# A change to a kernel

A Trainium2 kernel in raw Bass. Each change is traced through the code before it is run; then its result is given, and at the end why.

## The inputs

From the reference program:

~~~python
D_MODEL = 1024
BATCH = 1
SEQ = 512
DEPTH = 2
CHUNK = 64
Q_BLOCK = 128
A_WIDTH = D_MODEL // 2
CONV_WIDTH = 31
B_WIDTH = D_MODEL // 2
LRU_BLOCKS = 8
LRU_BLOCK_DIM = B_WIDTH // LRU_BLOCKS
LRU_CONV_WIDTH = 4
LRU_C = 8.0
IN_WIDTH = 2 * A_WIDTH + 2 * B_WIDTH
DIFF_HEADS = D_MODEL // 128
DIFF_HEAD_DIM = 64
DIFF_V_DIM = 2 * DIFF_HEAD_DIM
QK_WIDTH = DIFF_HEADS * 2 * DIFF_HEAD_DIM
V_WIDTH = DIFF_HEADS * DIFF_V_DIM
ROPE_THETA = 10000.0
D_FF = ((8 * D_MODEL // 3 + 255) // 256) * 256
LN_EPS = 1e-5
DN_ALPHA = (2 * DEPTH) ** 0.25
DN_BETA = (8 * DEPTH) ** -0.25
N_EVEN = (DEPTH + 1) // 2
N_ODD = DEPTH // 2
NEG_INF = -1e30
HEAD_DIM = 64
H_SB = 4
H_FOX = 4
H_MLA = 4
H_DIL = 4
N_HEADS_OUT = H_SB + H_FOX + H_MLA + H_DIL
D_MIX = N_HEADS_OUT * HEAD_DIM
MLA_Q_LORA = 256
MLA_KV_LORA = 128
MLA_NOPE = 64
MLA_ROPE = 32
MLA_V = HEAD_DIM
DIL_BRANCHES = ((128, 1), (512, 4), (2048, 16))
N_BR = len(DIL_BRANCHES)
N_SB = 3 * H_SB * HEAD_DIM
N_GROUPS = 4
TOP_K = 2
def setup_inputs(seed=0):
    out = dict(first_inputs(seed))
    for name, value in second_inputs(seed + 1).items():
        if name != "x":
            out[name + "_2"] = value
    return out
def setup_inputs(seed=0):
    import zlib
    import numpy as np
    out = dict(_drawn_inputs(seed))
    spreads = {}
    factors = {'even_b_in': 3.58,
     'even_conv_b': 4.077,
     'even_cnorm_g': 5.371,
     'even_cnorm_b': 6.999,
     'even_lru_conv_b': 3.647,
     'even_b_a': 42.303,
     'even_b_x': 33.098,
     'odd_subln_g': 5.683,
     'b_forget_2': 8.0,
     'g_cq_2': 8.0,
     'g_ckv_2': 5.064,
     'g_head_2': 3.994,
     'b_group_2': 23.966,
     'b_expert_2': 8.0}
    for name, (base, spread) in spreads.items():
        noise = np.random.default_rng([zlib.crc32(name.encode()), seed]).standard_normal(out[name].shape)
        drawn = base * np.exp(spread * noise) if base else spread * noise
        out[name] = __import__('jax').numpy.asarray(drawn.astype(out[name].dtype))
    for name, factor in factors.items():
        out[name] = (out[name] * factor).astype(out[name].dtype)
    return out
~~~

## The kernel

This version passes the check below. Parts that the changes do not touch are left out, as marked.

~~~python
from contextlib import ExitStack, contextmanager
from dataclasses import dataclass, field
import numpy as np
import concourse.bass as bass
from concourse import mybir
F32 = mybir.dt.float32
F32R = mybir.dt.float32r
U32 = mybir.dt.uint32
I32 = mybir.dt.int32
ALU = mybir.AluOpType
ACT = mybir.ActivationFunctionType
AX = mybir.AxisListType
P = 128
T = 512
D = 1024
DT = D // P
QB = T // P
# ... lines 18 to 29 left out
EXPERTS = 16
GROUPS = 4
ET = 4
RING = 4
SLOT = D
LAST = RING
# ... lines 36 to 47 left out
QUAD = P // 4
M_WIDE, M_BAND, M_SMALL, M_TRI, M_CHUNK, M_STRICT, M_ID = 0, 128, 384, 544, 800, 1056, 1184
M_COLS = 1312
# ... lines 51 to 65 stand in the diff
V_HEADS = 24
KNOPE, VMLA, LAT_COLS = 8 * ROPE1, 8 * ROPE1 + 256, 8 * ROPE1 + 512
SCORE_BANKS, AUX_BANK, O_BANK = 4, 6, 7
EARLY = 4
# ... lines 70 to 104 left out
    at, out = 0, {}
# ... lines 106 to 111 left out
class Counts:
    def __init__(self, eng):
        self.eng, self.n, self.turns = eng, {}, []
# ... lines 115 to 120 left out
    def add(self, event, k=1):
        self.n[event] = self.n.get(event, 0) + k
    @contextmanager
    def loop(self, turns, per):
        before = dict(self.n)
# ... lines 126 to 186 left out
    table = {"diff": M_CHUNK, "sb": M_STRICT}.get(kind, M_TRI)
# ... lines 188 to 190 left out
        turns = [upper(qb, c) if sub == 0 else lower(qb, c) for qb, c in rows]
# ... lines 192 to 198 left out
    wide, band, middle, end = dilated_columns(qb)
# ... lines 200 to 208 left out
def stage_of(kinds, jobs, ropes, scores, before):
# ... lines 210 to 214 left out
        s.m0 = before.m0 + sum(u.kind in ("diff", "sb") for u in before.units)
# ... lines 216 to 231 left out
        for bank in unit.banks:
# ... lines 233 to 236 left out
        unit.act, unit.dve, unit.first = (turned + 1) // 2, turned // 2, turned - sum(bool(b.turns) for b in unit.banks)
# ... lines 238 to 240 left out
    at = (0, 0)
    for h, head in enumerate(s.heads):
        at = max((scores[head.last] + 1, 1), (value_step(s, head) + 1, 1), (at[0] + at[1], 1 - at[1]))
# ... lines 244 to 247 left out
    first = EARLY * len(s.heads) // DT - 1
# ... lines 249 to 264 left out
def value_step(s, head):
# ... lines 266 to 269 left out
    first = {"dil": V_DIL + 8 + head.who - head.who % 2, "fox": V_FOX + 2 * head.who, "sb": V_SB + 2 * head.who}[head.kind]
    return next(t for t, (what, i) in enumerate(s.jobs) if what == "v" and i[0] == first)
def build(nc, a, out):
    es = ExitStack()
    xs_d = nc.dram_tensor("xs_d", (QB, P, D), F32).ap()
    ys_d = nc.dram_tensor("ys_d", (BLOCKS + 1, BLOCK, D), F32).ap()
    kept_d = nc.dram_tensor("kept_d", (QB, P, D), F32).ap()
    xs_all, ys_all = (t.rearrange("b p d -> (b p) d") for t in (xs_d, ys_d))
    with es:
        def sb(name, *shape, dt=F32):
            return es.enter_context(nc.sbuf_tensor("sb_" + name, list(shape), dt))
        def sem(name):
            return es.enter_context(nc.semaphore(name))
# ... lines 283 to 285 left out
        consts = sb("consts", P, C_COLS)
        p1 = sb("p1", P, NP1)
        p2 = sb("p2", P, LAYERS2 * NP2)
        moments = sb("moments", P, QB, 16)
# ... lines 290 to 296 stand in the diff
            "arena", [P, front + 2560 + 1280 + 512 + 1024 + (BIG + 12 + DT) * T + 2 * D], F32))
        base = nc.sbuf_base - 4 * arena.shape[1]
        def at(name, offset, *shape, dt=F32):
            return nc.alloc_sbuf_tensor_at("at_" + name, list(shape), dt, offset=base + 4 * offset)
# ... lines 301 to 343 left out
        after = at("after", gate_at, P, 2, T + 1)
# ... lines 345 to 361 left out
        raw = at("raw", 0, P, RAW, CHUNK)
        e_hi = at("e_hi", split_at, P, SPLIT, CHUNK, dt=F32R)
        e_lo = at("e_lo", split_at + SPLIT * CHUNK, P, SPLIT, CHUNK, dt=F32R)
        back = at("back", split_at + 4 * D, P, QB, 2, D)
        x_at = split_at + 2 * SPLIT * CHUNK
# ... lines 367 to 373 stand in the diff
        zeros = at("zeros", o_at + 3328, P, 256)
# ... lines 375 to 386 stand in the diff
        rec = shared[:, :, :].rearrange("p a t -> p (a t)")[:, 0:AT * 520].rearrange("p (j t) -> p j t", t=520)
        gates_w = at("gates_w", front, P, 2 * AT, P)
# ... lines 389 to 403 left out
        ps = es.enter_context(nc.psum_tensor("ps", [P, 8, T], F32))
# ... lines 405 to 486 left out
        hot_done = sem("hot_done")
        source_full = sem("source_full")
        xt_full = sem("xt_full")
# ... lines 490 to 496 stand in the diff
        turned_dve = sem("turned_dve")
        gb_in = sem("gb_in")
        x_ready = sem("x_ready")
        out_ready = sem("out_ready")
        raw_full = [sem(f"raw_full{b}") for b in range(RAW)]
# ... lines 502 to 507 stand in the diff
        xs_halved = sem("xs_halved")
        silu_done = sem("silu_done")
        eh_done = sem("eh_done")
        eh_turned = sem("eh_turned")
        eh_rounded = sem("eh_rounded")
        eh_halved = sem("eh_halved")
        y_out = sem("y_out")
        y_kept = sem("y_kept")
# ... lines 516 to 521 left out
        def settle(e):
            e.sem_inc(settled, 1)
        def load_tiles(e, c, groups, srcs, width):
            with c.loop(groups, {"group": 1}) as i:
                for b in range(RING):
                    e.wait_ge(slot_split[b], c.of("group", 1, 1))
                    src = srcs(i, b)
                    e.dma_start(ring[:, b, 0:width], src).then_inc(w_full[b], 16)
# ... lines 530 to 533 left out
        def split_dve(e, c, width, b, ahead):
            e.wait_ge(hi_done[b], c.of("group", 1, 1 + ahead))
            e.tensor_tensor(w_lo[:, b % 2, 0:width], ring[:, b, 0:width], w_hi[:, b % 2, 0:width].bitcast(F32),
                            ALU.subtract).then_inc(slot_split[b], 1)
        def take_tiles(e, c, groups, split, width, take, start=True, end=True, loop=True):
# ... lines 539 to 550 left out
            turns = groups - 1 if end else groups
# ... lines 552 to 559 left out
        def hidden_tiles(e, c, split, take, down, between=None):
# ... lines 561 to 629 left out
        def hidden_dve(e, c, b, j, hi, lo, gate=None):
# ... lines 631 to 1376 left out
            def turn(u):
                unit = units[u]
                if unit.kind in ("diff", "sb"):
                    e.wait_ge(mixed, s.m0 + sum(w.kind in ("diff", "sb") for w in units[:u + 1]))
                else:
                    e.wait_ge(exped, s.u0 + u + 1)
                if unit.kind == "dil":
                    slot, n = unit.banks[0].slot, QUAD * (unit.qb + 1)
                    wide, band, middle, end = dilated_columns(unit.qb)
                    blocks = [(at_, P) for at_ in range(band, middle, P)] + [(wide, n), (middle, n)]
                    for j, (at_, cols) in enumerate(blocks):
                        m = e.transpose(ps[0:cols, slot, quarter(j)], prob[:, slot, at_:at_ + cols], ident)
                    m.then_inc(turned_p, 1)
                    return
                for _, bank in turn_banks(unit):
                    for col, n, first, step, back in bank.turns:
                        for j in range(n):
                            at_ = col + (n - 1 - j if back else j) * P
                            m = e.transpose(ps[:, bank.slot, col + j * P:col + (j + 1) * P],
                                            prob[:, bank.slot, at_:at_ + P], ident)
                    m.then_inc(turned_p, 1)
# ... lines 1398 to 1449 left out
            def chunk(t, q):
                if q == 0:
                    e.wait_ge(slot_split[t], out_base + 2)
                    ready(t)
                return row_pass(e, SQUARE, spare_out, oh, t, q)
# ... lines 1455 to 1479 left out
            def first(base):
                pieces = [(0, 0), (0, 1), (0, 2), (1, 0), (1, 1), (1, 2)]
                for h in s.tail:
                    product(h)
                    chunk(*pieces.pop(0))
                e.wait_ge(evicted, s.j0 + len(s.jobs))
                while len(pieces) > 1:
                    chunk(*pieces.pop(0))
                turn_late(EARLY)
                turn_late(EARLY + 1)
                chunk(*pieces.pop(0))
                turn_late(EARLY + 2)
                turn_late(EARLY + 3)
                e.wait_ge(act_split, halves + 2 * DT)
                for t in range(2):
                    chunk(t, QB - 1).then_inc(tile_done[t], 1)
# ... lines 1496 to 1899 left out
        def out_act(e, c, s, gain):
# ... lines 1901 to 1907 left out
            else:
                head_roots(e, s, early, n, consts[:, C_EPS1:C_EPS1 + 1]).then_inc(root_done, 1)
# ... lines 1910 to 1922 left out
        def out_dve(e, c, s, gain):
            n, base, early = len(s.heads), c.of("group"), per_tile(s) * EARLY
# ... lines 1925 to 1941 left out
            for b in range(RING):
                e.sem_inc(bank_free[b], 2)
            c.add("halves", DT)
            c.add("group", 2)
        RG, RE, RPAD, RMAX, RIDX, RSEL, RV, RW = 0, 4, 24, 32, 40, 44, 48, 64
        ROH, RBOTH, RPLACE = 0, 32, 48
        def route_dve(e, c, l):
# ... lines 1949 to 1968 left out
            e.tensor_copy(route[:, :, RIDX:RIDX + 1], picks[:, :, 0:1]).then_inc(route_in, 1)
# ... lines 1970 to 1984 left out
            for q in range(QB):
                e.max_index(picks[:, q, :], route[:, q, RMAX:RMAX + 8], route[:, q, RE:RE + EXPERTS])
            e.tensor_tensor(route[:, :, RW:RW + 1], route[:, :, RMAX + 1:RMAX + 2], route[:, :, RMAX:RMAX + 1],
                            ALU.subtract).then_inc(route_in, 1)
# ... lines 1989 to 1999 stand in the diff
            e.drain()
            e.tensor_tensor(both, hot[0], hot[1], ALU.add).then_inc(hot_in, 1)
            e.wait_ge(rank_full, l + 1)
# ... lines 2003 to 2036 stand in the diff
            e.drain()
# ... lines 2038 to 2061 stand in the diff
                e.tensor_reduce(route[:, q, RW + 2:RW + 3], route[:, q, RV:RV + GROUPS], AX.X, ALU.add)
            e.tensor_scalar(route[:, :, RW + 3:RW + 4], route[:, :, RW:RW + 1], 1.0, None, ALU.add)
# ... lines 2064 to 2069 left out
        def route_act(e, c, l):
            e.wait_ge(route_in, c.of("routes", 2, 1))
            e.activation(route[:, :, RV:RV + GROUPS], route[:, :, RV:RV + GROUPS], ACT.Exp).then_inc(route_exp, 1)
            e.wait_ge(route_in, c.of("routes", 2, 2))
            e.activation(route[:, :, RW:RW + 1], route[:, :, RW:RW + 1], ACT.Exp).then_inc(route_exp, 1)
            c.add("routes")
        def logits_pe(e, l, q):
            e.wait_ge(turned_act, QB * l + q + 1)
            e.wait_ge(turned_dve, QB * (4 + 2 * l) + q + 1)
            for k in range(DT):
                at_ = l * NP2 + COL2["router"] + 20 * k
# ... lines 2081 to 2099 left out
        def tokens_act(e, l):
            for n in range(2 * QB):
                e.wait_ge(xt_full, l * (2 * QB) + n + 1)
                e.copy(x_tok[:, n // 2, T * (n % 2):T * (n % 2) + T], ps[:, 2 + n % 6, :]).then_inc(xt_out, 1)
        def rank_pe(e, c, l):
            e.wait_ge(hot_in, c.of("routes", 1, 1))
            c.add("routes")
            both = [places[:, 0:n, RBOTH:RBOTH + EXPERTS] for n in range(QB + 2)]
            e.matmul(ps[:, 1, 0:(QB + 1) * EXPERTS], consts[:, C_PRE:C_PRE + P], both[QB + 1], start=True, stop=False)
            for n in range(QB, 0, -1):
                m = e.matmul(ps[:, 1, (QB + 1 - n) * EXPERTS:(QB + 1) * EXPERTS], ones, both[n], start=False, stop=n == 1)
# ... lines 2111 to 2248 stand in the diff
                e.wait_ge(xs_rounded, l * 2 * (BLOCKS + 1) + 2 * b + half + 1)
                part = slice(4 * half, 4 * half + 4)
                e.tensor_tensor(xs_lo[:, part, :].rearrange("p a t -> p (a t)"), ps[:, 4 + half, :],
                                xs_hi[:, part, :].rearrange("p a t -> p (a t)").bitcast(F32), ALU.subtract)\
                    .then_inc(xs_halved, 1)
            def gated(b):
                e.wait_ge(silu_done, l * BLOCKS + b + 1)
                e.tensor_tensor(eh[:, :], eh[:, :], ps[:, 1, :], ALU.mult).then_inc(eh_done, 1)
            def eh_halve(b):
                e.wait_ge(eh_rounded, l * BLOCKS + b + 1)
# ... lines 2259 to 2319 stand in the diff
            settle(e)
            gather(0)
            e.wait_ge(turned, l * 2 * (BLOCKS + 1) + 2)
            settle(e)
            gather(1)
            for b in range(BLOCKS - 1):
                e.wait_ge(turned, (l * (BLOCKS + 1) + b) * 2 + 4)
                settle(e)
# ... lines 2328 to 2338 stand in the diff
                for n in range(2):
                    e.indirect_dma_start(back[:, q, n, :], None, ys_all,
# ... lines 2341 to 2393 left out
        def combine_pe(e, c, l):
            e.wait_ge(y_out, (l + 1) * (BLOCKS + 1))
# ... lines 2396 to 2401 left out
        def _(e):
            c = Counts(e)
            def load(dst, src, s):
                e.dma_start(dst, src).then_inc(s, 16)
# ... lines 2406 to 2437 left out
            attend_sp(e, c, stages[0])
            out_sp(e, c, stages[0], a["w_out1"])
# ... lines 2440 to 2446 stand in the diff
                settle(e)
                experts_sp(e, l)
# ... lines 2449 to 2454 left out
        def _(e):
            c = Counts(e)
# ... lines 2457 to 2463 stand in the diff
                mul_tiles(e, c, FT // 2, high)
                seen = 2 + c.of("hidden")
# ... lines 2466 to 2468 left out
                def first(base):
                    for t in range(2):
                        e.wait_ge(slot_split[t], base + 2)
                        if t == 0:
                            ready(0)
                        for q in (2, 3, 0, 1):
                            if t == 0 and q == 0:
                                for b in range(RING):
                                    e.wait_ge(bank_free[b], base + 1)
                            m = row_pass(e, DOWN, spare_ffn, (h_hi, h_lo), t, q)
                        m.then_inc(tile_done[t], 1)
# ... lines 2480 to 2575 left out
        def _(e):
# ... lines 2577 to 2581 left out
            e.dma_start(ys_d[0].rearrange("p (a t) -> p a t", t=256), blanks).then_inc(y_kept, 16)
            e.wait_ge(y_kept, 16)
            e.sem_inc(blank, 1)
# ... lines 2585 to 2593 left out
def constants():
    q, k = np.arange(P)[:, None], np.arange(P)[None, :]
    masks = np.zeros((P, M_COLS), np.float32)
    lane = np.arange(P)
# ... lines 2598 to 2608 left out
    consts = np.zeros((P, C_COLS), np.float32)
    consts[:, C_ID:C_ID + P] = np.eye(P)
    consts[:, C_ONE:C_ONE + P] = 1.0
    consts[:, C_EPS2], consts[:, C_EPS1] = RMS_EPS, LN_EPS
# ... lines 2613 to 2623 stand in the diff
        inv = np.float32(10000.0) ** (-np.arange(half, dtype=np.float32) / np.float32(half))
        ang = np.arange(T, dtype=np.float32)[None, :] * inv.astype(np.float32)[:, None]
# ... lines 2626 to 2651 left out
    return np.ascontiguousarray(np.concatenate(parts, axis=1))
def lay_out(i):
    g = {k: np.asarray(v) for k, v in i.items()}
    masks, consts, tabs = constants()
# ... lines 2656 to 2665 left out
    lane = np.arange(P)
# ... lines 2667 to 2676 left out
    at = {"sb": 0, "fox": 768, "f": 1536, "cq": 1540, "ckv": 1796, "kr": 1924, "dil": 1956}
# ... lines 2678 to 2689 left out
    w_lat = np.concatenate([g["w_uq_2"].reshape(LAYERS2, 2, P, 4 * ROPE1).transpose(0, 2, 1, 3).reshape(LAYERS2, P, -1),
                            ukv[:, :, :, 0, :].reshape(LAYERS2, P, 256), ukv[:, :, :, 1, :].reshape(LAYERS2, P, 256)],
                           axis=2)
# ... lines 2693 to 2727 left out
~~~

## The check

Each version is built for the chip and then run in the instruction-level simulator with its race detector on. The run must end, and the outputs must be finite and agree with the reference within bounds. A version can fail by a data race, a semaphore race, a deadlock, NaN or inf, wrong values, a read of memory that it has not written, or a refusal by the build. The simulator fills memory that was never written with NaN and refuses most reads of bytes that still belong to an earlier tile.

## Change 1, to the kernel above

~~~diff
--- before.py
+++ after.py
@@ -51,15 +51,18 @@
 C_ID, C_ONE, C_HEAD, C_LAT = 0, 128, 256, 304
 C_EPS2, C_EPS1 = C_HEAD + 46, C_HEAD + 47
 C_IOTA = 312
-C_PRE, C_FIRST, C_OVER = 328, 456, 472
-BLOCK = 128
-SPILLS = 7
-BLOCKS = EXPERTS + SPILLS
+C_PRE = 328
+BLOCK, PART = 128, 64
+PAIRS, WHOLE = 7, 9
+BLOCKS = PAIRS + WHOLE
+ORDER = [6, 0, 5, 1, 4, 2, 3] + list(range(PAIRS, BLOCKS))
 CHUNK = 2048
 RAW, SPLIT = 6, 3
-MARKS = BLOCKS + BLOCKS % 2
-C_BLOCK = C_OVER + SPILLS * EXPERTS
-C_SLOT = C_BLOCK + MARKS + 1
+WEIGHTED = 12 * PAIRS + 6 * WHOLE
+FED, STEPS = 6 * PAIRS, 6 * WHOLE
+SWITCH = 8 + 12 * (PAIRS - 1)
+C_BLOCK = C_PRE + P
+C_SLOT = C_BLOCK + BLOCKS + 1
 C_TOKEN = C_SLOT + BLOCK
 C_COLS = C_TOKEN + 2 * QB
 V_DIL, V_SB, V_FOX, V_MLA = 0, 12, 16, 20
@@ -290,7 +293,7 @@
         small = sb("small", P, 40)
         route = sb("route", P, QB, 96)
         slots = sb("slots", P, QB, 2, dt=U32)
-        spill = sb("spill", P, 8, dt=I32)
+        experts = sb("experts", P, 2, 2 * PAIRS + WHOLE, dt=I32)
         source = sb("source", P, BLOCKS, dt=U32)
         front = 8 * SLOT
         arena = es.enter_context(nc.sbuf_tensor(
@@ -367,7 +370,9 @@
         xs = at("xs", x_at, P, D)
         xs_hi = at("xs_hi", x_at + D, P, DT, BLOCK, dt=F32R)
         xs_lo = at("xs_lo", x_at + 2 * D, P, DT, BLOCK, dt=F32R)
+        xs_full = at("xs_full", x_at + D, P, DT, BLOCK)
         eh = at("eh", x_at + 3 * D, P, T)
+        eh_full = at("eh_full", x_at + 3 * D + T, P, ET, BLOCK)
         eh_hi = at("eh_hi", x_at + 3 * D + T, P, ET, BLOCK, dt=F32R)
         eh_lo = at("eh_lo", x_at + 3 * D + 2 * T, P, ET, BLOCK, dt=F32R)
         ey = at("ey", x_at + 3 * D + 3 * T, P, D)
@@ -375,12 +380,12 @@
         x_feat = at("x_feat", x_at + 4 * D + 3 * T, P, DT, T)
         rest_at = x_at + 8 * D + 3 * T
         hot_slot = at("hot_slot", x_at, P, 2 * QB, BLOCK, dt=F32R)
-        hot_block = at("hot_block", x_at + D, P, 2 * QB, MARKS, dt=F32R)
-        divided = at("divided", x_at + D + 256, P, 3, 2 * QB)
-        hot_flat = at("hot_flat", x_at + D + 512, P, 2 * QB, MARKS)
-        reached = at("reached", x_at + D + 768, P, 2 * QB, MARKS + 1)
+        hot_block = at("hot_block", x_at + D, P, 2 * QB, 2 * BLOCKS, dt=F32R)
+        divided = at("divided", x_at + D + 256, P, 4, 2 * QB)
+        hot_flat = at("hot_flat", x_at + D + 512, P, 2 * QB, BLOCKS)
+        reached = at("reached", x_at + D + 768, P, 2 * QB, BLOCKS + 1)
         places = at("places", rest_at, P, QB + 1, 64)
-        tally = at("tally", rest_at + 320, P, 192)
+        tally = at("tally", rest_at + 544, P, 512)
         picks = at("picks", rest_at + 512, P, QB, 8, dt=U32)
         sq = shared
         u_buf = o[:, :, :].rearrange("p a t -> p (a t)")[:, 0:AT * 544].rearrange("p (j t) -> p j t", t=544)
@@ -490,7 +495,7 @@
         xt_out = sem("xt_out")
         tok_kept = sem("tok_kept")
         x_scaled = sem("x_scaled")
-        spill_in = sem("spill_in")
+        experts_in = sem("experts_in")
         late_in = sem("late_in")
         prod_full = sem("prod_full")
         turned_act = sem("turned_act")
@@ -502,6 +507,7 @@
         rounded = sem("rounded")
         halved = sem("halved")
         used = sem("used")
+        fed = sem("fed")
         xs_in = sem("xs_in")
         turned = sem("turned")
         xs_rounded = sem("xs_rounded")
@@ -1989,11 +1995,12 @@
             e.drain()
             e.tensor_copy(route[:, :, RIDX:RIDX + 2], picks[:, :, 0:2])
             e.drain()
+            e.tensor_scalar(divided[:, 3, :].rearrange("p (q n) -> p q n", n=2), route[:, :, RIDX:RIDX + 2],
+                            -float(EXPERTS), None, ALU.add)
             place2 = divided[:, 2, :].rearrange("p (q n) -> p q n", n=2)
             hot = [places[:, 0:QB, ROH + EXPERTS * n:ROH + EXPERTS * (n + 1)] for n in range(2)]
             both, place = places[:, 0:QB, RBOTH:RBOTH + EXPERTS], places[:, 0:QB, RPLACE:RPLACE + EXPERTS]
             wide = [P, QB, EXPERTS]
-            first = consts[:, C_FIRST:C_FIRST + EXPERTS]
             for n in range(2):
                 e.tensor_tensor(hot[n], iota.unsqueeze(1).to_broadcast(wide),
                                 route[:, :, RIDX + n:RIDX + n + 1].to_broadcast(wide), ALU.is_equal)
@@ -2003,34 +2010,54 @@
             settle(e)
             rank = ps[:, 1, 0:QB * EXPERTS].rearrange("p (q n) -> p q n", n=EXPERTS)
             count = ps[:, 1, QB * EXPERTS:(QB + 1) * EXPERTS]
-            over, ends, shift = tally[:, 16:32], tally[:, 32:48], tally[:, 48:64]
-            e.tensor_scalar(over, count, float(BLOCK), None, ALU.is_gt)
-            e.tensor_scalar(place, rank, float(BLOCK), None, ALU.is_ge)
-            e.drain()
-            e.scalar_tensor_tensor(over, count, 2.0 * BLOCK, over, ALU.is_gt, ALU.add)
-            e.drain()
-            e.scalar_tensor_tensor(over, count, 3.0 * BLOCK, over, ALU.is_gt, ALU.add)
-            e.drain()
-            e.tensor_tensor_scan(ends, over, over, 0.0, ALU.add, ALU.bypass)
-            e.drain()
-            e.tensor_tensor(shift, ends, over, ALU.subtract)
-            later = tally[:, 64:64 + SPILLS * EXPERTS].rearrange("p (j n) -> p j n", n=EXPERTS)
-            e.tensor_tensor(later, ends.unsqueeze(1).to_broadcast([P, SPILLS, EXPERTS]),
-                            consts[:, C_OVER:C_OVER + SPILLS * EXPERTS].rearrange("p (j n) -> p j n", n=EXPERTS),
-                            ALU.is_le)
-            e.drain()
-            e.scalar_tensor_tensor(shift, shift, float(BLOCK), first, ALU.mult, ALU.subtract)
-            e.tensor_reduce(tally[:, 176:176 + SPILLS], later, AX.X, ALU.add)
-            e.drain()
-            e.tensor_scalar(shift, shift, float(BLOCK * (EXPERTS - 1)), None, ALU.add)
-            e.tensor_scalar(spill[:, 0:SPILLS], tally[:, 176:176 + SPILLS], float(EXPERTS - 1), None, ALU.min)\
-                .then_inc(spill_in, 1)
-            e.drain()
-            e.tensor_tensor(place, place, shift.unsqueeze(1).to_broadcast(wide), ALU.mult)
-            e.drain()
-            e.tensor_tensor(place, place, rank, ALU.add)
-            e.drain()
-            e.tensor_tensor(place, place, first.unsqueeze(1).to_broadcast(wide), ALU.add)
+            past = tally[:, 0:64].rearrange("p (n j) -> p n j", j=4)
+            kinds, upto = tally[:, 64:112], tally[:, 112:160]
+            fulls, bigs, smalls = (kinds[:, EXPERTS * n:EXPERTS * (n + 1)] for n in range(3))
+            rest, turn_, early, wide_, rank_, home, whole_, jump, edge, table = (
+                tally[:, 160 + EXPERTS * n:176 + EXPERTS * n] for n in range(10))
+            spread = tally[:, 320:321]
+            steps_ = consts[:, C_BLOCK + 1:C_BLOCK + 5]
+            e.tensor_tensor(past, count.unsqueeze(2).to_broadcast([P, EXPERTS, 4]),
+                            steps_.unsqueeze(1).to_broadcast([P, EXPERTS, 4]), ALU.is_ge)
+            e.drain()
+            e.tensor_reduce(fulls, past, AX.X, ALU.add)
+            e.drain()
+            e.scalar_tensor_tensor(rest, fulls, -float(BLOCK), count, ALU.mult, ALU.add)
+            e.tensor_scalar(edge, fulls, float(BLOCK), None, ALU.mult)
+            e.drain()
+            e.tensor_scalar(bigs, rest, float(PART), None, ALU.is_gt)
+            e.drain()
+            e.scalar_tensor_tensor(smalls, rest, 0.0, bigs, ALU.is_gt, ALU.subtract)
+            e.drain()
+            e.tensor_tensor_scan(upto, kinds, kinds, 0.0, ALU.add, ALU.bypass)
+            e.drain()
+            e.scalar_tensor_tensor(turn_, smalls, float(PART), upto[:, EXPERTS:2 * EXPERTS], ALU.mult, ALU.add)
+            e.tensor_scalar(spread, upto[:, 2 * EXPERTS - 1:2 * EXPERTS], -float(WHOLE), 0.0, ALU.add, ALU.max)
+            e.tensor_tensor(whole_, upto[:, 0:EXPERTS], fulls, ALU.subtract)
+            e.drain()
+            e.tensor_tensor(turn_, turn_, upto[:, 2 * EXPERTS:3 * EXPERTS], ALU.min)
+            e.tensor_scalar(whole_, whole_, float(BLOCK), float(BLOCK * PAIRS), ALU.mult, ALU.add)
+            e.drain()
+            e.tensor_scalar(early, turn_, float(WHOLE), None, ALU.is_le)
+            e.tensor_scalar(rank_, turn_, -float(WHOLE + 1), None, ALU.add)
+            e.drain()
+            e.tensor_tensor(wide_, early, bigs, ALU.max)
+            e.tensor_scalar(early, early, float(BLOCK * BLOCKS), None, ALU.mult)
+            e.drain()
+            e.scalar_tensor_tensor(wide_, rank_, spread, wide_, ALU.subtract, ALU.mult)
+            e.drain()
+            e.scalar_tensor_tensor(home, rank_, spread, wide_, ALU.add, ALU.add)
+            e.drain()
+            e.scalar_tensor_tensor(home, home, float(PART), early, ALU.mult, ALU.add)
+            e.tensor_tensor(table, edge, whole_, ALU.add)
+            e.tensor_tensor(place, rank, edge.unsqueeze(1).to_broadcast(wide), ALU.is_ge)
+            e.drain()
+            e.tensor_tensor(jump, home, table, ALU.subtract)
+            e.drain()
+            e.tensor_tensor(place, place, jump.unsqueeze(1).to_broadcast(wide), ALU.mult)
+            e.tensor_tensor(both, rank, whole_.unsqueeze(1).to_broadcast(wide), ALU.add)
+            e.drain()
+            e.tensor_tensor(place, place, both, ALU.add)
             e.drain()
             for n in range(2):
                 e.tensor_tensor(hot[n], hot[n], place, ALU.mult)
@@ -2038,24 +2065,30 @@
             for n in range(2):
                 e.tensor_reduce(place2[:, :, n:n + 1], hot[n], AX.X, ALU.add)
             e.drain()
-            flat = [P, 2 * QB, MARKS]
+            flat = [P, 2 * QB, BLOCKS]
             rest, passed = (divided[:, n, :] for n in range(2))
             e.tensor_scalar(slots[:, :, :], place2, float(BLOCK), None, ALU.add).then_inc(slots_in, 1)
-            e.tensor_tensor(reached[:, :, :], divided[:, 2, :].unsqueeze(2).to_broadcast([P, 2 * QB, MARKS + 1]),
-                            consts[:, C_BLOCK:C_BLOCK + MARKS + 1].unsqueeze(1).to_broadcast([P, 2 * QB, MARKS + 1]),
+            e.tensor_tensor(reached[:, :, :], divided[:, 2, :].unsqueeze(2).to_broadcast([P, 2 * QB, BLOCKS + 1]),
+                            consts[:, C_BLOCK:C_BLOCK + BLOCKS + 1].unsqueeze(1).to_broadcast([P, 2 * QB, BLOCKS + 1]),
                             ALU.is_ge)
             e.drain()
             e.tensor_reduce(passed, reached[:, :, :], AX.X, ALU.add)
-            e.tensor_tensor(hot_flat[:, :, :], reached[:, :, 0:MARKS], reached[:, :, 1:MARKS + 1], ALU.subtract)
+            e.tensor_tensor(hot_flat[:, :, :], reached[:, :, 0:BLOCKS], reached[:, :, 1:BLOCKS + 1], ALU.subtract)
             e.drain()
             e.scalar_tensor_tensor(rest, passed, -float(BLOCK), divided[:, 2, :], ALU.mult, ALU.add)
-            e.tensor_tensor(hot_block[:, :, :], hot_flat[:, :, :],
+            e.tensor_tensor(hot_block[:, :, 0:BLOCKS], hot_flat[:, :, :],
                             consts[:, C_TOKEN:C_TOKEN + 2 * QB].unsqueeze(2).to_broadcast(flat), ALU.mult)
+            e.tensor_tensor(hot_block[:, :, BLOCKS:2 * BLOCKS], hot_flat[:, :, :],
+                            divided[:, 3, :].unsqueeze(2).to_broadcast(flat), ALU.mult)
             e.drain()
             e.tensor_tensor(hot_slot[:, :, :], consts[:, C_SLOT:C_SLOT + BLOCK].unsqueeze(1).to_broadcast([P, 2 * QB, BLOCK]),
-                            rest.unsqueeze(2).to_broadcast([P, 2 * QB, BLOCK]), ALU.is_equal)                .then_inc(hot_done, 1)
+                            rest.unsqueeze(2).to_broadcast([P, 2 * QB, BLOCK]), ALU.is_equal).then_inc(hot_done, 1)
             e.wait_ge(source_full, l + 1)
+            settle(e)
             e.tensor_copy(source[:, :], ps[:, 1, 128:128 + BLOCKS]).then_inc(source_in, 1)
+            chosen = ps[:, 1, 128 + BLOCKS:128 + 2 * BLOCKS]
+            e.tensor_scalar(experts[:, 0, 0:BLOCKS], chosen, float(EXPERTS), float(EXPERTS - 1), ALU.add, ALU.min)
+            e.tensor_scalar(experts[:, 1, 0:BLOCKS], chosen, float(EXPERTS), None, ALU.add).then_inc(experts_in, 1)
             e.wait_ge(route_exp, c.of("routes", 2, 2))
             c.add("routes")
             for q in range(QB):
@@ -2111,138 +2144,192 @@
             m.then_inc(rank_full, 1)
             e.wait_ge(hot_done, l + 1)
             for n in range(2 * QB):
-                m = e.matmul(ps[:, 1, 128:128 + MARKS], hot_slot[:, n, :], hot_block[:, n, :], start=n == 0,
+                m = e.matmul(ps[:, 1, 128:128 + 2 * BLOCKS], hot_slot[:, n, :], hot_block[:, n, :], start=n == 0,
                              stop=n == 2 * QB - 1)
             m.then_inc(source_full, 1)
-        STEPS = 6 * BLOCKS
         HALF = [slice(512 * n, 512 * n + 512) for n in range(4)]
+        def chunk_in(l, n, i=0):
+            return i * 32 + 16 * (l * (WEIGHTED // RAW + 1) + n // RAW + 2)
+        def chunk_of(m):
+            return SWITCH + m if m < 4 else SWITCH + 4 + m
         def experts_pe(e, l):
             def turn(b, half):
                 for j in range(4):
                     k = 4 * half + j
                     m = e.transpose(ps[:, 4 + half, j * P:(j + 1) * P], xs[:, k * P:(k + 1) * P], ident)
                 m.then_inc(turned, 1)
-            def first(n, slot, pair):
-                e.wait_ge(halved, l * STEPS + n + 1 + RAW)
+            def fresh(n, i, lhs, bank0, pair, last):
+                a_, b_ = n % RAW, (n + 1) % RAW
+                e.wait_ge(raw_full[a_], chunk_in(l, n, i))
+                e.wait_ge(raw_full[b_], chunk_in(l, n, i))
+                settle(e)
                 for j in range(2):
                     k = 2 * pair + j
-                    for lhs, rhs in ((xs_hi, e_hi), (xs_hi, e_lo), (xs_lo, e_hi)):
-                        for bank in range(2):
-                            m = e.matmul(ps[:, bank, :], lhs[:, k, :], rhs[:, slot, HALF[2 * j + bank]],
-                                         start=k == 0 and lhs is xs_hi and rhs is e_hi,
-                                         stop=k == DT - 1 and lhs is xs_lo)
-                m.then_inc(used, 1)
-                return m
-            def second(n, slot, pair):
-                e.wait_ge(halved, l * STEPS + n + 1 + RAW)
+                    for bank in range(2):
+                        for part, slot in ((0, a_), (1, b_)):
+                            lanes = slice(PART * part, PART * part + PART)
+                            m = e.matmul(ps[lanes, bank0 + bank, :], lhs[:, k, lanes], raw[:, slot, HALF[2 * j + bank]],
+                                         start=k == 0, stop=k == last)
+                m.then_inc(fed, 1)
+            def rounded_(m_, slot, hi, lo, bank0, pair, last):
+                e.wait_ge(halved, l * STEPS + m_ + 1)
                 for j in range(2):
                     k = 2 * pair + j
-                    for lhs, rhs in ((eh_hi, e_hi), (eh_hi, e_lo), (eh_lo, e_hi)):
+                    for lhs, rhs in ((hi, e_hi), (hi, e_lo), (lo, e_hi)):
                         for bank in range(2):
-                            m = e.matmul(ps[:, 2 + bank, :], lhs[:, k, :], rhs[:, slot, HALF[2 * j + bank]],
-                                         start=k == 0 and lhs is eh_hi and rhs is e_hi,
-                                         stop=k == ET - 1 and lhs is eh_lo)
+                            m = e.matmul(ps[:, bank0 + bank, :], lhs[:, k, :], rhs[:, slot, HALF[2 * j + bank]],
+                                         start=k == 0 and lhs is hi and rhs is e_hi, stop=k == last and lhs is lo)
                 m.then_inc(used, 1)
-            def firsts(n, b, between):
+            def pair_firsts(n, i, b, between):
                 e.wait_ge(eh_done, l * BLOCKS + b)
                 settle(e)
                 for pair in range(4):
                     if pair % 2 == 0:
-                        e.wait_ge(xs_halved, l * 2 * (BLOCKS + 1) + 2 * b + pair // 2 + 1)
+                        e.wait_ge(xs_rounded, l * 2 * (BLOCKS + 1) + 2 * b + pair // 2 + 1)
                         settle(e)
-                    first(n + pair, (n + pair) % SPLIT if isinstance(n, int) else (1 + pair) % SPLIT, pair)
+                    fresh(n + 2 * pair, i, xs_full, 0, pair, DT - 1)
+                    between(pair)
+            def whole_firsts(m_, slot, b, between):
+                e.wait_ge(eh_done, l * BLOCKS + b)
+                settle(e)
+                for pair in range(4):
+                    if pair % 2 == 0:
+                        e.wait_ge(xs_halved, l * 2 * (WHOLE + 1) + 2 * (b - PAIRS) + pair // 2 + 1)
+                        settle(e)
+                    rounded_(m_ + pair, (slot + pair) % SPLIT, xs_hi, xs_lo, 0, pair, DT - 1)
                     between(pair)
             def eh_turn(b):
                 e.wait_ge(eh_done, l * BLOCKS + b + 1)
                 for j in range(ET):
                     m = e.transpose(ps[:, 6, j * P:(j + 1) * P], eh[:, j * P:(j + 1) * P], ident)
                 m.then_inc(eh_turned, 1)
-            def seconds(n, b, slot):
-                e.wait_ge(eh_halved, l * BLOCKS + b + 1)
+            def pair_seconds(n, i, b):
+                e.wait_ge(eh_rounded, l * BLOCKS + b + 1)
                 settle(e)
                 e.wait_ge(y_out, l * (BLOCKS + 1) + b + 1)
                 settle(e)
                 for pair in range(2):
-                    second(n + pair, (slot + pair) % SPLIT, pair)
-            e.wait_ge(xs_in, l * 16 * (BLOCKS + 1) + 16)
-            settle(e)
-            turn(0, 0)
-            turn(0, 1)
-            def early(pair):
+                    fresh(n + 2 * pair, i, eh_full, 2, pair, ET - 1)
+            def whole_seconds(m_, slot, b):
+                e.wait_ge(eh_halved, l * WHOLE + b - PAIRS + 1)
+                settle(e)
+                e.wait_ge(y_out, l * (BLOCKS + 1) + b + 1)
+                settle(e)
+                for pair in range(2):
+                    rounded_(m_ + pair, (slot + pair) % SPLIT, eh_hi, eh_lo, 2, pair, ET - 1)
+            def begin(pair):
                 if pair == 1:
                     e.wait_ge(xs_in, l * 16 * (BLOCKS + 1) + 32)
                     settle(e)
                     turn(1, 0)
                 if pair == 3:
                     turn(1, 1)
-            firsts(0, 0, early)
-            with e.Fori(0, BLOCKS - 1) as i:
+            def around(b):
                 def inside(pair):
                     if pair == 0:
-                        eh_turn(i)
+                        eh_turn(b)
                     if pair == 1:
-                        e.wait_ge(xs_in, (l * (BLOCKS + 1) + i) * 16 + 48)
+                        e.wait_ge(xs_in, (l * (BLOCKS + 1) + b) * 16 + 48)
                         settle(e)
-                        turn(i + 2, 0)
+                        turn(b + 2, 0)
                     if pair == 3:
-                        turn(i + 2, 1)
-                firsts(i * 6 + 4, i + 1, inside)
-                seconds(i * 6 + 8, i, 8 % SPLIT)
+                        turn(b + 2, 1)
+                return inside
+            e.wait_ge(xs_in, l * 16 * (BLOCKS + 1) + 16)
+            settle(e)
+            turn(0, 0)
+            turn(0, 1)
+            pair_firsts(0, 0, 0, begin)
+            with e.Fori(0, PAIRS - 1) as i:
+                pair_firsts(8, i, i + 1, around(i))
+                pair_seconds(16, i, i)
+            whole_firsts(0, 0, PAIRS, around(PAIRS - 1))
+            pair_seconds(SWITCH + 4, 0, PAIRS - 1)
+            with e.Fori(0, WHOLE - 1) as i:
+                whole_firsts(i * 6 + 4, 4, i + (PAIRS + 1), around(i + PAIRS))
+                whole_seconds(i * 6 + 8, 8, i + PAIRS)
             eh_turn(BLOCKS - 1)
-            seconds(STEPS - 2, BLOCKS - 1, (STEPS - 2) % SPLIT)
+            whole_seconds(STEPS - 2, STEPS - 2, BLOCKS - 1)
         def experts_act(e, l):
-            def round_(n, raw_slot, slot, turns):
-                e.wait_ge(raw_full[raw_slot], turns)
-                e.wait_ge(used, l * STEPS + n + 1)
+            def round_(m_, m0, turns):
+                raw_slot, slot = chunk_of(m0) % RAW, m0 % SPLIT
+                e.wait_ge(raw_full[raw_slot], turns + chunk_in(l, chunk_of(m0)))
+                e.wait_ge(used, l * STEPS + m_ + 1)
                 e.activation(e_hi[:, slot, :], raw[:, raw_slot, :], ACT.Copy).then_inc(rounded, 1)
-            def xs_round(b, half):
+            def xs_take(b, half, to):
                 e.wait_ge(turned, l * 2 * (BLOCKS + 1) + 2 * b + half + 1)
-                e.copy(xs_hi[:, 4 * half:4 * half + 4, :].rearrange("p a t -> p (a t)"), ps[:, 4 + half, :])\
+                e.copy(to[:, 4 * half:4 * half + 4, :].rearrange("p a t -> p (a t)"), ps[:, 4 + half, :])\
                     .then_inc(xs_rounded, 1)
-            def silu(last):
-                e.wait_ge(used, l * STEPS + last + 1 + SPLIT)
+            def silu():
                 e.activation(eh[:, :], ps[:, 0, :], ACT.Silu).then_inc(silu_done, 1)
-            def eh_round(b):
+            def eh_take(b, to):
                 e.wait_ge(eh_turned, l * BLOCKS + b + 1)
-                e.copy(eh_hi[:, :, :].rearrange("p a t -> p (a t)"), ps[:, 6, :]).then_inc(eh_rounded, 1)
-            def y_take(b, last):
-                e.wait_ge(used, l * STEPS + last + 1 + SPLIT)
+                e.copy(to[:, :, :].rearrange("p a t -> p (a t)"), ps[:, 6, :]).then_inc(eh_rounded, 1)
+            def y_take(b):
                 e.wait_ge(y_kept, (l * (BLOCKS + 1) + b + 2) * 16)
                 e.copy(ey[:, :], ps[:, 2:4, :].rearrange("p a t -> p (a t)")).then_inc(y_out, 1)
-            full = l * (STEPS // RAW) * 16
-            for n in range(2):
-                round_(n, n % RAW, n % SPLIT, full + 16 * (n // RAW + 1))
             e.wait_ge(tok_kept, (l + 1) * QB * 16)
+            xs_take(0, 0, xs_full)
+            xs_take(0, 1, xs_full)
             for q in range(QB):
                 e.activation(x_tok[:, q, :], x_tok[:, q, :], ACT.Copy, scale=ALPHA).then_inc(x_scaled, 1)
-            xs_round(0, 0)
-            xs_round(0, 1)
-            for j in range(4):
-                n = j + 2
-                round_(n, n % RAW, n % SPLIT, full + 16 * (n // RAW + 1))
-                if j == 2:
-                    xs_round(1, 0)
-            silu(3)
-            xs_round(1, 1)
-            with e.Fori(0, BLOCKS - 1) as i:
+            xs_take(1, 0, xs_full)
+            e.wait_ge(fed, l * FED + 4)
+            silu()
+            xs_take(1, 1, xs_full)
+            with e.Fori(0, PAIRS - 2) as i:
+                e.wait_ge(fed, i * 6 + (l * FED + 4))
+                y_take(i - 1)
+                eh_take(i, eh_full)
+                xs_take(i + 2, 0, xs_full)
+                e.wait_ge(fed, i * 6 + (l * FED + 8))
+                silu()
+                xs_take(i + 2, 1, xs_full)
+            last = PAIRS - 2
+            e.wait_ge(fed, l * FED + 6 * last + 4)
+            y_take(last - 1)
+            eh_take(last, eh_full)
+            xs_take(last + 2, 0, xs_hi)
+            e.wait_ge(fed, l * FED + 6 * last + 8)
+            silu()
+            xs_take(last + 2, 1, xs_hi)
+            for m_ in range(2):
+                round_(m_, m_, 0)
+            e.wait_ge(fed, l * FED + 6 * last + 10)
+            y_take(last)
+            round_(2, 2, 0)
+            eh_take(last + 1, eh_full)
+            round_(3, 3, 0)
+            xs_take(last + 3, 0, xs_hi)
+            e.wait_ge(used, l * STEPS + 4 + SPLIT)
+            silu()
+            xs_take(last + 3, 1, xs_hi)
+            for m_ in range(4, 6):
+                round_(m_, m_, 0)
+            with e.Fori(0, WHOLE - 1) as i:
                 for j in range(6):
-                    n = j + 6
-                    round_(i * 6 + n, n % RAW, n % SPLIT, i * 16 + (full + 16 * (n // RAW + 1)))
+                    round_(i * 6 + (6 + j), 6 + j, i * 16)
                     if j == 0:
-                        y_take(i - 1, i * 6 + 3)
+                        e.wait_ge(fed, (l + 1) * FED)
+                        e.wait_ge(used, i * 6 + (l * STEPS + 4 + SPLIT))
+                        y_take(i + (PAIRS - 1))
                     if j == 1:
-                        eh_round(i)
+                        eh_take(i + PAIRS, eh_hi)
                     if j == 2:
-                        xs_round(i + 2, 0)
+                        xs_take(i + (PAIRS + 2), 0, xs_hi)
                     if j == 3:
-                        silu(i * 6 + 7)
-                        xs_round(i + 2, 1)
-            y_take(BLOCKS - 2, STEPS - 3)
-            eh_round(BLOCKS - 1)
-            y_take(BLOCKS - 1, STEPS - 1)
+                        e.wait_ge(used, i * 6 + (l * STEPS + 8 + SPLIT))
+                        silu()
+                        xs_take(i + (PAIRS + 2), 1, xs_hi)
+            e.wait_ge(used, l * STEPS + STEPS - 2 + SPLIT)
+            y_take(BLOCKS - 2)
+            eh_take(BLOCKS - 1, eh_hi)
+            e.wait_ge(used, l * STEPS + STEPS + SPLIT)
+            y_take(BLOCKS - 1)
         def experts_dve(e, l):
-            def halve(n, raw_slot, slot):
-                e.wait_ge(rounded, l * STEPS + n + 1)
+            def halve(m_, m0):
+                raw_slot, slot = chunk_of(m0) % RAW, m0 % SPLIT
+                e.wait_ge(rounded, l * STEPS + m_ + 1)
                 e.tensor_tensor(e_lo[:, slot, :], raw[:, raw_slot, :], e_hi[:, slot, :].bitcast(F32), ALU.subtract)\
                     .then_inc(halved, 1)
             def xs_halve(b, half):
@@ -2259,61 +2346,95 @@
                 e.tensor_tensor(eh_lo[:, :, :].rearrange("p a t -> p (a t)"), ps[:, 6, :],
                                 eh_hi[:, :, :].rearrange("p a t -> p (a t)").bitcast(F32), ALU.subtract)\
                     .then_inc(eh_halved, 1)
-            for n in range(2):
-                halve(n, n % RAW, n % SPLIT)
-            xs_halve(0, 0)
-            xs_halve(0, 1)
-            for j in range(4):
-                n = j + 2
-                halve(n, n % RAW, n % SPLIT)
-                if j == 2:
-                    xs_halve(1, 0)
-            gated(0)
-            xs_halve(1, 1)
-            with e.Fori(0, BLOCKS - 1) as i:
+            with e.Fori(0, PAIRS - 1) as i:
+                gated(i)
+            xs_halve(PAIRS, 0)
+            gated(PAIRS - 1)
+            xs_halve(PAIRS, 1)
+            for m_ in range(4):
+                halve(m_, m_)
+            xs_halve(PAIRS + 1, 0)
+            gated(PAIRS)
+            xs_halve(PAIRS + 1, 1)
+            for m_ in range(4, 6):
+                halve(m_, m_)
+            with e.Fori(0, WHOLE - 1) as i:
                 for j in range(6):
-                    n = j + 6
-                    halve(i * 6 + n, n % RAW, n % SPLIT)
+                    halve(i * 6 + (6 + j), 6 + j)
                     if j == 1:
-                        eh_halve(i)
+                        eh_halve(i + PAIRS)
                     if j == 2:
-                        xs_halve(i + 2, 0)
+                        xs_halve(i + (PAIRS + 2), 0)
                     if j == 3:
-                        gated(i + 1)
-                        xs_halve(i + 2, 1)
+                        gated(i + (PAIRS + 1))
+                        xs_halve(i + (PAIRS + 2), 1)
             eh_halve(BLOCKS - 1)
         def experts_sp(e, l):
-            def chunk(n, slot, src):
-                e.wait_ge(halved, l * STEPS + n + 1)
-                e.dma_start(raw[:, slot, :], src).then_inc(raw_full[slot], 16)
-            for p in range(4):
-                chunk(p, p % RAW, a["w_up2"][l, 0, p])
-            with e.Fori(0, EXPERTS - 1) as i:
+            def slot_free(n):
+                before = n - RAW
+                if SWITCH <= before < SWITCH + 4:
+                    e.wait_ge(halved, l * STEPS + before - SWITCH + 1)
+                elif before >= SWITCH + 8:
+                    e.wait_ge(halved, l * STEPS + before - SWITCH - 4 + 1)
+                elif before >= SWITCH + 4:
+                    e.wait_ge(fed, l * FED + (before - 4) // 2 + 1)
+                elif before >= 0:
+                    e.wait_ge(fed, l * FED + before // 2 + 1)
+            def chunk(n, src, holds):
+                slot_free(n)
+                e.dma_start(raw[:, n % RAW, :], src, cond=holds).then_inc(raw_full[n % RAW], 16)
+            def expert_of(b, part):
+                lane = PART * part
+                now = e.value_load(experts[lane:lane + 1, 0, b:b + 1], min_val=0, max_val=EXPERTS - 1)
+                held = e.value_load(experts[lane:lane + 1, 1, b:b + 1], min_val=0, max_val=EXPERTS)
+                return now, held < EXPERTS
+            def up_pair(n, at_):
                 for p in range(4):
-                    chunk(i * 6 + (4 + p), (4 + p) % RAW, a["w_up2"][l, i + 1, p])
+                    for part in range(2):
+                        chunk(n + 2 * p + part, a["w_up2"][l, at_[part][0], p], at_[part][1])
+            def down_pair(n, at_):
                 for p in range(2):
-                    chunk(i * 6 + (8 + p), (8 + p) % RAW, a["w_down2"][l, i, p])
-            before = EXPERTS - 1
-            e.wait_ge(spill_in, l + 1)
+                    for part in range(2):
+                        chunk(n + 2 * p + part, a["w_down2"][l, at_[part][0], p], at_[part][1])
+            def up_whole(n, at_):
+                for p in range(4):
+                    chunk(n + p, a["w_up2"][l, at_[0], p], at_[1])
+            def down_whole(n, at_):
+                for p in range(2):
+                    chunk(n + p, a["w_down2"][l, at_[0], p], at_[1])
+            for slot in range(RAW):
+                e.dma_start(raw[:, slot, :], a["w_up2"][l, slot // 4, slot % 4]).then_inc(raw_full[slot], 16)
+            e.wait_ge(experts_in, l + 1)
             settle(e)
-            for s in range(SPILLS):
-                now = e.value_load(spill[0:1, s:s + 1], min_val=0, max_val=EXPERTS - 1)
-                n = (EXPERTS - 1 + s) * 6 + 4
-                for p in range(4):
-                    chunk(n + p, (n + p) % RAW, a["w_up2"][l, now, p])
-                for p in range(2):
-                    chunk(n + 4 + p, (n + 4 + p) % RAW, a["w_down2"][l, before, p])
-                before = now
-            for p in range(2):
-                chunk(STEPS - 2 + p, (STEPS - 2 + p) % RAW, a["w_down2"][l, before, p])
+            for slot in range(RAW):
+                e.wait_ge(raw_full[slot], chunk_in(l, slot) - 16)
+            settle(e)
+            here = [expert_of(ORDER[0], part) for part in range(2)]
+            up_pair(0, here)
+            for b in range(PAIRS - 1):
+                coming = [expert_of(ORDER[b + 1], part) for part in range(2)]
+                up_pair(8 + 12 * b, coming)
+                down_pair(16 + 12 * b, here)
+                here = coming
+            coming = expert_of(PAIRS, 0)
+            up_whole(SWITCH, coming)
+            down_pair(SWITCH + 4, here)
+            here = coming
+            for g in range(WHOLE - 1):
+                coming = expert_of(PAIRS + g + 1, 0)
+                up_whole(SWITCH + 8 + 6 * g, coming)
+                down_whole(SWITCH + 12 + 6 * g, here)
+                here = coming
+            down_whole(WEIGHTED - 2, here)
         def experts_pool(e, l):
             for q in range(QB):
                 e.wait_ge(xt_out, l * (2 * QB) + 2 * q + 2)
                 settle(e)
                 e.dma_start(xs_d[q], x_tok[:, q, :]).then_inc(tok_kept, 16)
             def gather(b):
-                e.indirect_dma_start(xs[:, :], None, xs_all, bass.IndirectOffsetOnAxis(ap=source[:, b:b + 1], axis=0))\
-                    .then_inc(xs_in, 16)
+                at_ = ORDER[b]
+                e.indirect_dma_start(xs[:, :], None, xs_all,
+                                     bass.IndirectOffsetOnAxis(ap=source[:, at_:at_ + 1], axis=0)).then_inc(xs_in, 16)
             e.wait_ge(tok_kept, (l + 1) * QB * 16)
             settle(e)
             e.wait_ge(source_in, l + 1)
@@ -2328,11 +2449,11 @@
                 gather(min(b + 2, BLOCKS - 1))
                 e.wait_ge(y_out, l * (BLOCKS + 1) + b + 1)
                 settle(e)
-                e.dma_start(ys_d[b], ey[:, :]).then_inc(y_kept, 16)
+                e.dma_start(ys_d[ORDER[b - 1] + 1 if b else 0], ey[:, :]).then_inc(y_kept, 16)
             for b in range(BLOCKS - 2, BLOCKS):
                 e.wait_ge(y_out, l * (BLOCKS + 1) + b + 2)
                 settle(e)
-                e.dma_start(ys_d[b + 1], ey[:, :]).then_inc(y_kept, 16)
+                e.dma_start(ys_d[ORDER[b] + 1], ey[:, :]).then_inc(y_kept, 16)
             e.wait_ge(y_kept, ((l + 1) * (BLOCKS + 1) + 1) * 16)
             settle(e)
             for q in range(QB):
@@ -2440,7 +2561,7 @@
             feed_forward(1)
             for l in range(LAYERS2):
                 if l:
-                    e.wait_ge(halved, l * STEPS + RAW)
+                    e.wait_ge(halved, l * STEPS)
                 attend_sp(e, c, stages[1 + l])
                 out_sp(e, c, stages[1 + l], a["w_out2"][l])
                 e.wait_ge(tile_done[RING - 1], c.of("group", 1, 1))
@@ -2457,7 +2578,6 @@
             for s in (*tile_done, *slot_split, *bank_free):
                 e.sem_inc(s, 1)
             e.sem_inc(hid_done, 2)
-            e.sem_inc(halved, RAW)
             e.sem_inc(used, SPLIT)
             def feed_forward(n):
                 c.add("halves", DT)
@@ -2613,11 +2733,9 @@
     consts[:, C_LAT], consts[:, C_LAT + 1] = 1.0 / (2 * P), 1.0 / P
     consts[:, C_IOTA:C_IOTA + EXPERTS] = np.arange(EXPERTS)
     consts[:, C_PRE:C_PRE + P] = q < k
-    consts[:, C_FIRST:C_FIRST + EXPERTS] = BLOCK * np.arange(EXPERTS)
-    consts[:, C_BLOCK:C_BLOCK + MARKS + 1] = BLOCK * np.arange(MARKS + 1)
+    consts[:, C_BLOCK:C_BLOCK + BLOCKS + 1] = BLOCK * np.arange(BLOCKS + 1)
     consts[:, C_SLOT:C_SLOT + BLOCK] = np.arange(BLOCK) - BLOCK
     consts[:, C_TOKEN:C_TOKEN + 2 * QB] = np.repeat(np.arange(QB), 2) * P + np.arange(P)[:, None]
-    consts[:, C_OVER:C_OVER + SPILLS * EXPERTS] = np.repeat(np.arange(SPILLS), EXPERTS)
     tabs = np.zeros((P, 4, T), np.float32)
     tabs[:, 2, :] = 1.0
     def angles(half):
~~~

### Trace

1. Hunks in order.
- Constants: BLOCK 128, PART 64, PAIRS 7, WHOLE 9, BLOCKS 16, WEIGHTED 138, FED 42, STEPS 54, SWITCH 80, C_BLOCK 456, C_SLOT 473.
- `spill` becomes `experts` [P,2,23] I32.
- New F32 names `xs_full` and `eh_full` lie on the bytes of `xs_hi` and `eh_hi`.
- `hot_block` [P,8,32], `divided` [P,4,8], `reached` [P,8,17], `tally` moved to rest_at+544 with 512 columns.
- Semaphores: `experts_in`, new `fed`.
- `route_dve`: new placement arithmetic, two writes of `experts` from bank 1.
- `rank_pe`: output ps[:,1,128:160].
- `experts_pe`, `experts_act`, `experts_dve`, `experts_sp`, `experts_pool` rewritten; conditional DMAs into `raw`; ORDER.
- The preload of `halved` is removed, and the SP layer wait becomes `l * STEPS`.

2. Layout. From x_at+D: `hot_block` 0..256, `divided` 256..288, `hot_flat` 512..640, `reached` 768..904. These are disjoint. `picks` ends at rest_at+544, where `tally` starts; its ten tables end at column 320, and `spread` is column 320. `tally` ends at rest_at+1056 against 512 before. The arena total needs BIG and the offsets, whose lines are left out, so it cannot be formed.

3. Routing. `kinds` is 48 columns, all written before the scan, and drains separate each write from the reads that follow it. `turn_` for a big expert is min(fulls+big rank, fulls+bigs+earlier smalls), which is the first term. Turns up to 9 give home = 64·(2·rank_)+2048 with rank_ = turn−10, so turn 1 maps to 896, block 7. A late big gets 128·rank_, a whole pair block. A late small gets 64·(rank_+spread). Do the seven pair blocks suffice? A full uses 128 tokens, a big at least 65, a small at least 1, with 1024 in all. With 15 bigs and 1 small, spread is 6 and the small sits at 64·12 = 768, block 6. With 7 fulls and 16 smalls, there are 14 halves, blocks 0 to 6. It fits. `chosen` is expert−16 for a filled slot and 0 for an empty one, so `held < EXPERTS` is false only for empty slots.

4. `raw_full` counts. Per layer each slot gets 1 preload and 138/6 = 23 chunks, 24 in all. `chunk_in(l,n)` = 16·(24l + n//6 + 2), so chunk 0 is 32. One trip of 12 chunks adds 32. SP's wait `chunk_in(l, slot) - 16` is the preload. The count holds if a DMA with a false `cond` still increments; the Trainium skill does not say, and the verdict does not rest on it.

5. `slot_free`. Chunk 6 reuses chunk 0 and waits `fed` ≥1. Chunks 0..79 are 40 `fresh` calls. Chunk 90 (before 84) waits 41, and chunk 93 waits 42. Chunk 86 (before 80) waits `halved` ≥1, and chunk 94 (before 88, m=4) waits 5. `chunk_of(53)` = 137 is the last chunk. Each reload follows its last reader.

6. Totals per layer. `fed` 4+36+2 = 42. `used` 4+48+2 = 54. `rounded` 2+2+2+48 = 54, and `halved` 54. `xs_halved` 2+2+16 = 20 = 2·(WHOLE+1). `eh_halved` 9. `y_out` 5+1+1+8+2 = 17. `turned` 34. `eh_done` 6+1+1+8 = 16. Every total matches its multiplier.

7. Can the switch deadlock? `whole_firsts(0)` needs `halved` 1..4. ACT's `round_(0..2)` need `used` ≤3, the preload. `round_(3)` needs 4, the first `rounded_`, and it follows `eh_take(6)`, fed by `eh_turn(6)` after pair 0. DVE runs `gated(6)` before `halve(0)`. `pair_seconds(84)` needs chunks 84 to 87: 84 and 85 wait `fed` 40, 86 and 87 wait `halved` 1 and 2. `round_(4)` reads chunk 88 and needs `halved` 3. No cycle appears.

8. Is `xs_full` overwritten while PE still reads it? `xs_take(b+1,0)` waits for `turn(b+1,0)`, issued after pair 1 of block b. A transpose is a matmul, and the Trainium skill page "PSUM — Partial Sum Buffer" states that matmuls start and complete in program order. So k=0..3 have been read by then, and half 1 follows pair 3 the same way. `eh_take(i)` follows `eh_turn(i)`, issued after `pair_seconds(i-1)`. `turn(b+2,0)` reuses bank 4 after the `xs_rounded` wait for block b+1. At block 7, `turn(8,0)` follows the `xs_halved` wait. These close.

9. PSUM in `fresh`. The outputs sit on partitions 0..63 and 64..127 of one bank, which are different quadrants and column tiles, each with `start=k == 0`. The groups are independent. `silu` after `fed` ≥4 follows the last write of bank 0. The seconds wait on `y_out` before banks 2 and 3 are rewritten. Operands are plain F32 on both sides.

10. Bank 1 at the end of `route_dve`. In the passing code the last read of bank 1 is `tensor_copy(source...)` with `.then_inc(source_in, 1)`. PE's first expert write hangs on it through pool `wait_ge(source_in)`, then gather, then `xs_in`. Two reads of `chosen` = ps[:,1,144:160] now come after that increment. What orders them before the first `fresh`, which writes ps[lanes,1,0:512]? `fresh` waits `raw_full` ≥ `chunk_in` = 32. That value needs chunk 0, and SP issues chunk 0 after `e.wait_ge(experts_in, l + 1)`. `experts_in` rides on the second read. The first read, writing `experts[:,0]`, has no increment of its own, and SP loads those bytes. The PSUM page gives VectorE's queue as strict FIFO, and both instructions have the same shape. Completion of the earlier one is not separately signalled, which leaves a small doubt. It is write-then-signal on one engine, not a same-engine read-after-write.

11. Is the `raw` preload too early? It has no wait inside `experts_sp`. The old first chunks waited `halved` ≥ l·STEPS+n+1 against a preload of 6, which was already met at entry. The guard is the `tile_done[RING - 1]` wait before `experts_sp`, and it stays. Slots 4 and 5 load at the same point as they did before. `halved` ≥54 before layer 1 is the last `halve`, and the last `fresh` precedes the `used` increments that lead to it.

12. ACT order. `xs_take(0,·)` writes x_at+D..2D, the bytes of `hot_block` and `divided`. `turned` follows the gather, which follows `source_in`, `source_full` and `hot_done`, so their readers are done. The scaling of `x_tok` still follows the `tok_kept` wait. `y_take(i-1)` at i=0 copies banks 2 and 3 after `fed` ≥4, and PE touches only banks 0, 1 and 4 to 6 then. The copy goes to `ys_d[0]`, which no slot names. `ey` is rewritten after `y_kept` ≥ (b+2)·16, and only one store is in flight at a time.

13. Indices. Gather b uses `source[:, ORDER[b]]`, weights use `ORDER[b]`, and the store goes to `ys_d[ORDER[b]+1]`. `slots` = place+128 names the same row. Empty halves multiply finite stale weights, which the preload guarantees, and their rows are never gathered back. SP makes 46 `value_load` calls per layer; the register limit is not in the printed lines.

14. Weighing. No step found a certain fault. The counts close, and the routing fits 16 blocks. The riskiest new access is the read of `chosen` in bank 1 against the first `fresh`, closed by `e.wait_ge(experts_in, l + 1)` and the `raw_full` waits. The open points are the unsignalled write of `experts[:,0]`, the extent of `tally`, the aliased F32 names and the register count. The forecast is a pass, with a data race or a build refusal as the next most likely outcomes.

Verdict before the run: it passes the check (chance of passing: 62 in 100).

### Result

The version passed the check. It also gave the right result on a Trainium2 chip.

## Why change 1 passed

A near version read memory that it had not written, or went out of bounds:

~~~text
RuntimeError: Attempt to read data for sbuf tensor at_raw_103 (id: 73) accessed memory that's potentially conflicting with
  - at_ring_49 (line 303, 
~~~

From that version to this one:

~~~diff
--- before.py
+++ after.py
@@ -2150,5 +2150,5 @@
         HALF = [slice(512 * n, 512 * n + 512) for n in range(4)]
         def chunk_in(l, n, i=0):
-            return i * 32 + 16 * (l * (WEIGHTED // RAW) + n // RAW + 1)
+            return i * 32 + 16 * (l * (WEIGHTED // RAW + 1) + n // RAW + 2)
         def chunk_of(m):
             return SWITCH + m if m < 4 else SWITCH + 4 + m
@@ -2403,5 +2403,10 @@
                 for p in range(2):
                     chunk(n + p, a["w_down2"][l, at_[0], p], at_[1])
+            for slot in range(RAW):
+                e.dma_start(raw[:, slot, :], a["w_up2"][l, slot // 4, slot % 4]).then_inc(raw_full[slot], 16)
             e.wait_ge(experts_in, l + 1)
+            settle(e)
+            for slot in range(RAW):
+                e.wait_ge(raw_full[slot], chunk_in(l, slot) - 16)
             settle(e)
             here = [expert_of(ORDER[0], part) for part in range(2)]
~~~

The weakest place is the read of `raw` in `fresh` after a skipped load. `chunk` issues `e.dma_start(raw[:, n % RAW, :], src, cond=holds)`, and `holds` is `held < EXPERTS`, false for an empty half block. The kernel before the change loaded every chunk unconditionally.

`fresh` reads both slots regardless. The first block is `ORDER[0]`, block 6, the last pair block and the likeliest to be empty; without the preload, its chunks 0 to 5 are the first writes of all six slots.

The deciding rule comes from the check and the message: most reads of bytes that still belong to an earlier tile are refused. The near version had no preload, and its read of `at_raw_103` conflicted with `at_ring_49`. The reader is not named; it is likely a matmul of `fresh`, released because the skipped DMA still raised `raw_full`.

The loop `e.dma_start(raw[:, slot, :], a["w_up2"][l, slot // 4, slot % 4])` writes every slot in each layer. `chunk_in` counts that load: 24 per slot per layer, 32 for chunk 0. The wait `chunk_in(l, slot) - 16` lands the preload before the slot's next DMA; the Trainium skill page "DMA: Bandwidth & Descriptors" states that a shared queue does not order a DMA after an earlier DMA's write. The near version on a chip: not run.

The trace in hindsight. One clause is false: step 4 says that the verdict does not rest on whether a DMA with a false `cond` still increments. The waits of `fresh` on `chunk_in` count every chunk, skipped ones included, so without that increment an empty block would leave PE waiting and the version would deadlock. Steps 4 and 13 decided it: step 4 counted the preload into `raw_full`, and step 13 saw that it covers empty halves, though it argued from finite values, not from ownership of the bytes. Step 14 ranked the `chosen` read riskiest; the near run points to `raw`.

The result settles for these runs: the extent of `tally` (step 2, left-out lines), the 46 `value_load` calls, the aliased F32 names, and the write of `experts[:,0]`, which the race detector did not flag. Step 4 left open whether a false `cond` still increments; the near message makes that likely in the simulator.

To carry over. When a load into a reused SBUF region becomes conditional while its reader stays unconditional, find the unconditional write of those bytes under the reader's name before the first read on each reuse. Then recount every wait on that slot's semaphore with the extra load included.
